# A change to a kernel

A Trainium2 kernel in raw Bass. Each change is traced through the code before it is run; then its result is given, and at the end why.

## The inputs

From the reference program:

~~~python
D_MODEL = 1024
BATCH = 1
SEQ = 256
DEPTH = 4
CTX_LEN = 256
GRID_W = 64
N_MIXERS = 3
EPS = 1e-6
NA_HEADS = 16
NA_HEAD_DIM = D_MODEL // NA_HEADS
NA_KH = 8
NA_KW = 16
NA_SCALE = NA_HEAD_DIM ** -0.5
RET_HEADS = 4
RET_QK_DIM = D_MODEL // RET_HEADS
RET_V_DIM = 2 * D_MODEL // RET_HEADS
RET_CHUNK = 128
ROPE_BASE = 10000.0
CONV_WIDTH = 31
FFN_HIDDEN = 2816
FFN_CONV_WIDTH = 3
N_NA_LAYERS = (DEPTH + 2) // 3
N_RET_LAYERS = (DEPTH + 1) // 3
N_CONV_LAYERS = DEPTH // 3
kernel_name = 'hybrid_na_retnet_conformer_dit'
F32 = jnp.float32
_drawn_inputs = setup_inputs
def setup_inputs(seed: int = 0) -> dict:
    key = jax.random.key(seed)
    ks = iter(jax.random.split(key, 48))
    D = D_MODEL
    def nrm(shape, scale):
        return jax.random.normal(next(ks), shape, F32) * scale
    base_logit = jnp.log(jnp.power(2.0, 5.0 + jnp.arange(RET_HEADS, dtype=F32)) - 1.0)
    return {
        'x': nrm((BATCH, SEQ, D), 1.0),
        'c': nrm((BATCH, D), 1.0),
        'ctx': nrm((BATCH, CTX_LEN, D), 1.0),
        'c_ctx': nrm((D,), 1.0),
        'ada_w': nrm((DEPTH, D, 6 * D), D ** -0.5),
        'ada_b': nrm((DEPTH, 6 * D), 0.02),
        'norm_mix': 1.0 + nrm((DEPTH, D), 0.1),
        'norm_ffn': 1.0 + nrm((DEPTH, D), 0.1),
        'na_w_qkv': nrm((N_NA_LAYERS, D, 3 * D), D ** -0.5),
        'na_w_o': nrm((N_NA_LAYERS, D, D), D ** -0.5),
        'na_q_gain': 1.0 + nrm((N_NA_LAYERS, NA_HEAD_DIM), 0.1),
        'na_k_gain': 1.0 + nrm((N_NA_LAYERS, NA_HEAD_DIM), 0.1),
        'na_rpb': nrm((N_NA_LAYERS, NA_HEADS, 2 * NA_KH - 1, 2 * NA_KW - 1), 0.1),
        'ret_w_q': nrm((N_RET_LAYERS, D, RET_HEADS * RET_QK_DIM), D ** -0.5),
        'ret_w_k': nrm((N_RET_LAYERS, D, RET_HEADS * RET_QK_DIM), D ** -0.5),
        'ret_w_v': nrm((N_RET_LAYERS, D, RET_HEADS * RET_V_DIM), D ** -0.5),
        'ret_w_g': nrm((N_RET_LAYERS, D, RET_HEADS * RET_V_DIM), D ** -0.5),
        'ret_w_o': nrm((N_RET_LAYERS, RET_HEADS * RET_V_DIM, D), (RET_HEADS * RET_V_DIM) ** -0.5),
        'ret_gn_gain': 1.0 + nrm((N_RET_LAYERS, RET_HEADS * RET_V_DIM), 0.1),
        'ret_decay_logit': base_logit + nrm((N_RET_LAYERS, 2, RET_HEADS), 0.1),
        'cv_w_pw1': nrm((N_CONV_LAYERS, D, 2 * D), D ** -0.5),
        'cv_b_pw1': nrm((N_CONV_LAYERS, 2 * D), 0.02),
        'cv_w_dw': nrm((N_CONV_LAYERS, CONV_WIDTH, D), CONV_WIDTH ** -0.5),
        'cv_b_dw': nrm((N_CONV_LAYERS, D), 0.02),
        'cv_ln_g': 1.0 + nrm((N_CONV_LAYERS, D), 0.1),
        'cv_ln_b': nrm((N_CONV_LAYERS, D), 0.02),
        'cv_w_pw2': nrm((N_CONV_LAYERS, D, D), D ** -0.5),
        'cv_b_pw2': nrm((N_CONV_LAYERS, D), 0.02),
        'ffn_w_up': nrm((DEPTH, D, 2 * FFN_HIDDEN), D ** -0.5),
        'ffn_w_dw': nrm((DEPTH, FFN_CONV_WIDTH, FFN_HIDDEN), FFN_CONV_WIDTH ** -0.5),
        'ffn_b_dw': nrm((DEPTH, FFN_HIDDEN), 0.02),
        'ffn_w_down': nrm((DEPTH, FFN_HIDDEN, D), FFN_HIDDEN ** -0.5),
    }
def setup_inputs(seed=0):
    import zlib
    import numpy as np
    out = dict(_drawn_inputs(seed))
    spreads = {}
    factors = {'na_q_gain': 4.091,
     'na_k_gain': 4.361,
     'na_rpb': 8.0,
     'cv_b_pw1': 8.0,
     'cv_b_dw': 8.0,
     'cv_ln_b': 8.0,
     'cv_b_pw2': 6.909,
     'ffn_b_dw': 3.375}
    for name, (base, spread) in spreads.items():
        noise = np.random.default_rng([zlib.crc32(name.encode()), seed]).standard_normal(out[name].shape)
        drawn = base * np.exp(spread * noise) if base else spread * noise
        out[name] = __import__('jax').numpy.asarray(drawn.astype(out[name].dtype))
    for name, factor in factors.items():
        out[name] = (out[name] * factor).astype(out[name].dtype)
    return out
~~~

## The kernel

This version passes the check below. Parts that the changes do not touch are left out, as marked.

~~~python
from contextlib import ExitStack
import numpy as np
import concourse.bass as bass
from concourse import mybir
F32 = mybir.dt.float32
F32R = mybir.dt.float32r
ALU = mybir.AluOpType
ACT = mybir.ActivationFunctionType
AX = mybir.AxisListType.X
P = 128
D = 1024
C = D // P
CTX = 256
SEQ = 256
T = CTX + SEQ
# ... lines 16 to 20 left out
CT = slice(0, CTX)
XT = slice(CTX, T)
NA_HEADS = 16
# ... lines 24 to 49 left out
MODS = 6 * D // P
FIRST_SLICES = 4
ADA_FIRST = FIRST_SLICES
# ... lines 53 to 62 stand in the diff
HALVED = (0, 2, 1, 1, 1, 2, 1, 0)
V_BANKS = (6, 7, 0, 1), (2, 3, 4, 5)
QKV_BANKS = (0, 1, 2, 3), (4, 5, 6, 7)
FAR = 1e30
class Step:
    def __init__(self, first, per=0, i=0):
        self.first, self.per, self.i = first, per, i
# ... lines 70 to 72 left out
    def ahead(self, k):
        return Step(self.first + k, self.per, self.i)
# ... lines 75 to 77 left out
    for layer in range(DEPTH):
# ... lines 79 to 143 left out
def build(nc, x, ada, weights, ada_in, ada_bias, gain, na_gain, rpb, na_mask, rope, decay, dist, gn_gain,
# ... lines 145 to 147 left out
    with ctx:
# ... lines 149 to 162 left out
        total = sb("total", [P, T])
        square = sb("square", [P, 2, T])
# ... lines 165 to 170 stand in the diff
        bias_ada = sb("bias_ada", [P, DEPTH, 6 * C])
# ... lines 172 to 182 left out
        one = sb("one", [P, P])
# ... lines 184 to 186 left out
        eps = sb("eps", [P, 1])
# ... lines 188 to 247 left out
        cond_ready = sem("cond_ready")
# ... lines 249 to 271 left out
        last_squared = sem("last_squared")
# ... lines 273 to 276 left out
        norm_summed = sem("norm_summed")
        ctx_made = sem("ctx_made")
        ctx_added = sem("ctx_added")
        norm_root = sem("norm_root")
        token_rstd = sem("token_rstd")
        norm_diagonal = sem("norm_diagonal")
        norm_rstd = sem("norm_rstd")
        scale_ready = sem("scale_ready")
        norm_scaled = sem("norm_scaled")
        h_hi = sem("h_hi")
        h_ready = sem("h_ready")
# ... lines 288 to 379 left out
        def upto(r, tok):
            return 2 * r + 1 if tok == CT or r == 2 * DEPTH - 1 else 2 * r + 2
# ... lines 382 to 388 left out
        def spread_bank(r, tok):
            return bank[7 if HALVED[r] and tok == XT else 5]
        def streams(tok):
            return 2 if tok == ALL else 1
        def shared(n):
            return ALONE <= n < IN_SLICES or any(p["hosts"] and p["cond_up"] <= n < p["cond_down"] for p in layers)
        def shared_before(n):
            return sum(shared(q) for q in range(n))
        def weighed(n):
            return 2 * (n + 1) - shared_before(n + 1)
# ... lines 399 to 404 stand in the diff
            return sum(len(qkv_blocks(q, n)) for q in range(0, layer, 3) for n in range(4)) \
                + sum(len(qkv_blocks(layer, n)) for n in range(y))
        def halves(tok):
            return ((1, XT),) if tok == XT else ((0, CT), (1, XT))
        FIRST_CONSTS = [(identity, ident), (ones, one)]
# ... lines 410 to 425 left out
        def _(sp):
# ... lines 427 to 458 left out
            for layer, p in enumerate(layers):
                done = 0
                if layer % 3 == 2:
                    refill_and_shift(p)
                    done = 2 * C
# ... lines 464 to 472 left out
        def _(pool):
# ... lines 474 to 481 left out
            def scale_weights(n, per=0, i=0):
                pool.wait_ge(cond_weighed, weighed(n) + per * i)
                w = cond_w[:, n % COND_SLOTS, :]
                g.tensor_tensor(w, w, cond[:, 0, :], ALU.mult).then_inc(cond_scaled, 1)
# ... lines 486 to 496 left out
            def pairs_staged(layer):
# ... lines 498 to 500 left out
                else:
                    pool.wait_ge(norm_summed, 2)
                    pool.wait_ge(ada_rows_made, 4)
                some = NA_HEADS // 2
                for half in range(2):
                    if half:
                        pool.wait_ge(rel_ready, 2 * j + 1)
                    for par in range(2):
                        for a in range(6):
                            at = (j * NA_HEADS + some * half) * RPB_H * RPB_W + (a + 5 - par) * RPB_W - 48
# ... lines 511 to 531 stand in the diff
                    if b < 2:
                        pool.wait_ge(inverted, h.u0 // 2 + n // 2 + 1)
                        g.tensor_scalar(prob[n % 6][:, CT], prob[n % 6][:, CT], rinv[:, n // 2 % 4, par:par + 1], None,
                                        ALU.mult).then_inc(narrow_scaled, 1)
                pool.wait_ge(p_turned, h.u0 + h.n)
            g.memset(csilu[:, :, :], 0.0).then_inc(c_ready, 1)
            g.memset(eps[:, :], EPS).then_inc(c_ready, 1)
# ... lines 539 to 544 left out
            for layer, p in enumerate(layers):
# ... lines 546 to 567 left out
                else:
                    pool.wait_ge(norm_summed, upto(r, XT))
                    g.dma_start(quad_in[:, :], quad).then_inc(quad_loaded, 16)
                    g.memset(U[:, :, :, 0:CONV_PAD], 0.0).then_inc(pads_cleared, 1)
                    g.memset(U[:, :, :, CTX + CONV_PAD:], 0.0).then_inc(pads_cleared, 1)
                    pool.wait_ge(pads_cleared, 2)
# ... lines 574 to 579 stand in the diff
                                        quad_one.unsqueeze(1).to_broadcast([P, 4 * QUADS[c], QUAD]),
                                        quad_in[:, diagonals].unsqueeze(2).to_broadcast([P, 4 * QUADS[c], QUAD]), ALU.mult)\
# ... lines 582 to 607 left out
        def _(pe):
            t = nc.tensor
            def idle_products(count, b=7):
                for n in range(count):
                    t.transpose(bank[b][:, 0:P], ident[:, :], ident[:, :])
# ... lines 613 to 620 left out
            def tile(index, static, groups, hi, lo, tok, ready=None):
                pe.wait_ge(tile_free, index + 1)
                dst, k, count = bank[static % 4], 0, sum(n for _, n in groups)
# ... lines 624 to 632 left out
            def two_tiles(index, steps, tok, ready):
                pe.wait_ge(tile_free, index + len(steps))
                pe.wait_ge(lo_split, steps[-1].n + 1)
                for k in range(C):
                    pe.wait_ge(h_ready, ready + k + 1)
# ... lines 638 to 642 left out
            def three_tiles(index, steps, ready, r):
# ... lines 644 to 649 left out
                pe.wait_ge(lo_split, steps[1].n + 1)
                for k in range(C):
                    pe.wait_ge(h_ready, ready + k + 1)
# ... lines 653 to 662 stand in the diff
                for k in range(C):
                    pe.wait_ge(h_ready, ready + C + k + 1)
                    for m in range(2):
                        last = three(bank[m][:, XT], steps[m], slice(P * k, P * k + P), Hhi[:, k, XT],
# ... lines 667 to 670 left out
            def last_halves(index, tiles, groups, hi, lo, r):
# ... lines 672 to 681 left out
                done = 0
                for m in tiles:
# ... lines 684 to 692 stand in the diff
                            k, done = k + 1, done + 1
                        last.then_inc(weights_used, 1)
            def ada_product(dst, k, moving):
                j = k % 4
# ... lines 697 to 702 stand in the diff
                             start=b == blocks[0], stop=False)
                pe.wait_ge(last_squared, upto(r, tok))
                for b in blocks:
                    last = t.matmul(bank[4][:, 2 * b:2 * b + 2], last_square[:, P * b:P * b + P], one[:, 0:2],
                                    start=False, stop=b == blocks[-1])
                last.then_inc(norm_summed, streams(tok))
            def first_norm_sum():
                for n, (done, c) in enumerate(((first_added, 3), (first_added_too, 7))):
                    pe.wait_ge(done, 3)
# ... lines 712 to 714 left out
                last.then_inc(norm_summed, 2)
            def first_slice(nth):
                if nth:
                    pe.wait_ge(rows_copied, nth)
                for k in range(C):
                    if k % 2 == 0:
                        pe.wait_ge(first_ada[4 * nth + k // 2], 16)
                    last = ada_product(bank[6], k, ada_raw[:, 4 * nth + k // 2, 512 * (k % 2):512 * (k % 2) + 512])
                last.then_inc(ada_rows_made, 1)
            def first_cols(nth):
# ... lines 725 to 727 left out
                for q in range(4):
# ... lines 729 to 735 stand in the diff
                for i, peeled_off in peeled(pe, count // 2):
                    for y in range(2):
                        for b in range(TB):
                            if not peeled_off:
                                pe.wait_ge(tile_free, tile0 + b + 1 + TB * (y - 1) + 2 * TB * i)
                            elif V_BANKS[y][b] < 4:
# ... lines 742 to 752 left out
            def na(layer, p):
# ... lines 754 to 794 left out
                def by_streams():
                    pe.wait_ge(tile_free, tile0 + 2)
                    for k in range(C):
                        if k % 2 == 0:
                            pe.wait_ge(lo_split, p["mix"] + k // 2 + 1)
                        pe.wait_ge(h_ready, p["mix_ready"] + k + 1)
# ... lines 801 to 808 stand in the diff
                        last = chunk_products(0, k, (2, 3))
# ... lines 810 to 829 left out
                def scores(n):
                    i, par, b = h.units[n]
                    keys = CT if b < 2 else ALL
                    half = slice(64 * par, 64 * par + 64)
# ... lines 834 to 891 left out
            def retention(p):
# ... lines 893 to 899 left out
                def scores(h):
                    for kb in range(TB):
# ... lines 902 to 905 left out
                        dst = bank[kb][:, :] if kb < 2 else bank[2][:, CTX * (kb - 2):CTX * (kb - 1)]
# ... lines 907 to 953 left out
            def conv(p):
                def gated(c):
                    steps = [Step(p["mix"] + 2 * c + m) for m in range(2)]
# ... lines 957 to 1005 left out
                t.matmul(bank[3][:, :], one[:, :], ln_rest, start=True, stop=True).then_inc(ln_rest_spread, 1)
                pe.wait_ge(ln_diagonal, 1)
                t.matmul(bank[4][:, :], one[:, :], diagonal[:, :], start=True, stop=True).then_inc(ln_spread, 1)
# ... lines 1009 to 1016 left out
            def ffn(layer, p):
                last_layer = layer == DEPTH - 1
                tok = XT if last_layer else ALL
# ... lines 1020 to 1028 stand in the diff
                        two_tiles(p["up_tile"], steps[:2], tok, p["ffn_ready"])
                    elif first:
                        three_tiles(p["up_tile"], steps[:3], p["ffn_ready"], r)
                    for m in range(4):
                        if not (first and m < (2 if last_layer else 3)):
                            tile(p["up_tile"] + m + 4 * i, m, [(steps[m], C)], Hhi, Hlo, tok)
# ... lines 1035 to 1042 left out
            for r in range(2):
                for k in range(C):
                    last = t.matmul(bank[2 * r + k // 4][:, P * (k % 4):P * (k % 4 + 1)],
                                    csilu[:, k, r:r + 1].to_broadcast([P, P]), ident[:, :], start=True, stop=True)
# ... lines 1047 to 1056 stand in the diff
                if layer % 3 == 0:
                    na(layer, p)
                elif layer % 3 == 1:
# ... lines 1060 to 1064 left out
        def _(act):
# ... lines 1066 to 1069 left out
            def split(st):
                st = st.ahead(LEAD)
                if not isinstance(st.n, int) or st.n < n_groups:
                    split_group(st)
# ... lines 1074 to 1076 left out
            def sum_products(n, per=0, i=0):
                nth = shared_before(n)
                act.wait_ge(cond_scaled, nth + 1 + per * i)
                w = cond_w[:, n % COND_SLOTS, :]
                a.activation(w, w, ACT.Copy, accum_out=cond_sum[:, n % COND_SLOTS, 0:1]).then_inc(cond_summed, 1)
            def reload(n, end, per=0, i=0):
                if n + COND_SLOTS < end:
                    if shared(n):
                        act.wait_ge(cond_summed, shared_before(n) + 1 + per * i)
                    else:
                        act.wait_ge(cond_weighed, weighed(n) + per * i)
                    load_weights(n + COND_SLOTS, per, i)
            def square_last(r, tok):
# ... lines 1090 to 1092 left out
                    act.wait_ge(tile_free, FREE0 + residual_end(r))
# ... lines 1094 to 1099 stand in the diff
            def high(r, half, first, end):
                k0 = 2 * C * r + (C * half if r < 2 * DEPTH - 1 else 0)
                hs = XT if half else CT
                for c in range(first, end):
                    act.wait_ge(norm_scaled, k0 + c + 1)
# ... lines 1105 to 1129 stand in the diff
                last_layer = layer == DEPTH - 1
# ... lines 1131 to 1143 left out
                def placed(y):
                    part = 1 - y // 2
                    tok = XT if len(qkv_blocks(layer, y)) == 2 else ALL
                    for c in range(4):
                        act.wait_ge(qk_turned, 4 * (4 * j + y) + c + 1)
                        a.activation(QK[:, C * part + 4 * (y % 2) + c, tok], bank[QKV_BANKS[y % 2][c]][:, tok], ACT.Copy,
                                     scale=qk_gain[:, j, part:part + 1]).then_inc(qk_placed, 1)
                def evict_v(y):
                    act.wait_ge(weights_used, p["v"] + 4 * y + 4)
                    for b in range(2, TB):
                        a.activation(V[:, b, 512 * y:512 * (y + 1)], bank[QKV_BANKS[y][b]][:, :], ACT.Copy)\
# ... lines 1155 to 1165 stand in the diff
                    for n in range(COND_SLOTS):
# ... lines 1167 to 1200 left out
                def exponentials(n):
# ... lines 1202 to 1206 left out
                    a.activation(prob[n % 6][:, keys], bank[n % 4][:, keys], ACT.Exp, bias=peak[:, n % 4:n % 4 + 1],
                                 scale=1.0 if b < 2 else -1.0, accum_out=psum_p[:, n // 2 % 4, par:par + 1]).then_inc(exped, 1)
# ... lines 1209 to 1222 left out
                        split(Step(p["v"] + 8 - late + LATE_SPLITS.index(s)))
                a.preload_act_table(ACT.Sqrt)
                for m in range(C if last_layer else C - 2):
                    split(Step(p["o"] + m))
                    if layer == 0 and 1 <= m <= IN_OUT:
                        reload(IN_SLICES + m - 1, p["cond_end"])
            def retention(p):
                act.wait_ge(weights_used, p["mix"])
                act.dma_start(cos_sin[:, :, :], rope).then_inc(cos_loaded, 16)
                act.dma_start(cvf, cv_filter).then_inc(cos_loaded, 16)
# ... lines 1233 to 1236 left out
                a.activation(small[:, 1, :], small[:, 0, :], ACT.Exp, scale=-1.0).then_inc(lg_step, 1)
                act.wait_ge(lg_step, 3)
                a.activation(small[:, 2, :], small[:, 1, :], ACT.Ln, bias=1.0).then_inc(lg_step, 1)
                def decays(h):
                    act.wait_ge(dist_loaded, 16 * (h + 1))
                    for way in range(2):
                        lg = log_gamma[:, RET_HEADS * way + h:RET_HEADS * way + h + 1]
                        a.activation(decay_t[:, way, :], decay_t[:, way, :], ACT.Exp, scale=lg).then_inc(decayed, 1)
# ... lines 1245 to 1262 left out
                for h in range(RET_HEADS):
# ... lines 1264 to 1270 left out
                    a.activation(sd4[:, :], mv[:, :, 1], ACT.Sqrt, bias=eps[:, :]).then_inc(gn_root, 1)
# ... lines 1272 to 1286 left out
                a.preload_act_table(ACT.Sqrt)
# ... lines 1288 to 1303 stand in the diff
                    if c >= 2:
# ... lines 1305 to 1312 stand in the diff
                        w = cvf[:, c, tap:tap + 1]
                        if n == 0:
                            if c >= 2:
                                act.wait_ge(taps_summed, c - 1)
                            a.activation(pooled[:, k, :].rearrange("p (s n) -> p s n", s=2), window, ACT.Copy, scale=w)\
# ... lines 1318 to 1322 left out
                        a.activation(products[:, i % PRODUCTS, :].rearrange("p (s n) -> p s n", s=2), window, ACT.Copy,
                                     scale=w).then_inc(product_made, 1)
# ... lines 1325 to 1335 left out
                for c in range(C):
                    act.wait_ge(ln_scaled, c + 1)
                    a.activation(hb[:, c % 2, :], hb[:, c % 2, :], ACT.Silu, bias=cvb[:, 4, c:c + 1],
                                 scale=cvb[:, 3, c:c + 1]).then_inc(ln_silu, 1)
# ... lines 1340 to 1342 left out
                a.preload_act_table(ACT.Sqrt)
                for m in range(1, C - 2):
                    split(Step(p["o"] + m))
# ... lines 1346 to 1352 stand in the diff
                for i in bodies(act, FC // 2):
                    for m in range(4):
# ... lines 1355 to 1357 left out
                        if m % 2 == 0:
                            a.activation(cv[:, k, tok], cv[:, k, tok], ACT.Gelu_apprx_tanh).then_inc(gelu_done, 1)
# ... lines 1360 to 1390 left out
            def first_high(c):
                for half, hs in halves(ALL):
                    act.wait_ge(norm_scaled, 2 * c + half + 1)
                    a.activation(Hhi[:, c, hs], ring[(2 * c + half) % 4][:, hs], ACT.Identity,
                                 bias=mod[:, 0, c, half:half + 1]).then_inc(h_hi, 1)
# ... lines 1396 to 1422 left out
        def _(dve):
# ... lines 1424 to 1428 left out
            def split(st):
                st = st.ahead(LEAD)
                if not isinstance(st.n, int) or st.n < n_groups:
                    split_group(st)
            mod_slices = mod[:, :, :, :].rearrange("p l c s -> p (l c) s")
            bias_slices = bias_ada[:, :, :].rearrange("p l c -> p (l c)")
            def weigh(n, scratch, per=0, i=0, follows=True):
                slot = n % COND_SLOTS
                dve.wait_ge(cond_loaded[slot], 16 * (n // COND_SLOTS + 1) + 16 * (per // COND_SLOTS) * i)
                if follows:
                    cond_store(n - COND_SLOTS, per, i)
                    dve.wait_ge(mod_ready, 4 * ADA_FIRST + n - COND_SLOTS + 1 + per * i)
                w = cond_w[:, slot, :]
                first = weighed(n - 1) if n else 0
                for q, r in enumerate((1,) if shared(n) else (0, 1)):
                    if first + q:
                        dve.wait_ge(cond_weighed, first + q + per * i)
                    last = v.scalar_tensor_tensor(scratch, w, 1.0, cond[:, r, :],
                                                  ALU.mult, ALU.mult, accum_out=cond_sum[:, slot, r:r + 1])
                    last.then_inc(cond_weighed, 1)
# ... lines 1449 to 1457 left out
            def cond_flush(end):
                for n in range(end - COND_SLOTS, end):
                    cond_store(n)
# ... lines 1461 to 1473 stand in the diff
                v.scalar_tensor_tensor(scale[:, part, :, :],
                                       mod[:, layer % 2, C * (3 * part + 1):C * (3 * part + 2), :],
                                       1.0, gains[:, layer, part, :].unsqueeze(2).to_broadcast([P, C, 2]),
                                       ALU.add, ALU.mult).then_inc(scale_ready, 1)
                dve.wait_ge(scale_ready, r + 1)
            def normed_chunks(r, half, first, end):
                layer, part = r // 2, r % 2
                hs = XT if half else CT
                ready = layers[layer]["ffn_ready" if part else "mix_ready"]
                ready += C * half if r < 2 * DEPTH - 1 else 0
                def low(c):
                    dve.wait_ge(h_hi, ready + c + 1)
                    v.scalar_tensor_tensor(Hlo[:, c, hs], ring[c % 4][:, hs],
                                           mod[:, layer % 2, 3 * C * part + c, half:half + 1],
                                           Hhi[:, c, hs].bitcast(F32), ALU.add, ALU.subtract).then_inc(h_ready, 1)
                if first == 0:
                    dve.wait_ge(norm_rstd, upto(r, XT if half else CT))
                for c in range(first, end):
# ... lines 1492 to 1502 stand in the diff
                normed_chunks(r, 1, 0, C)
            def first_store(nth):
# ... lines 1505 to 1516 left out
                done = scale_ready if nth == FIRST_SLICES - 1 else first_scaled
# ... lines 1518 to 1521 left out
            def first_chunk(c, between=()):
                for half, hs in halves(ALL):
# ... lines 1524 to 1526 left out
                    v.scalar_tensor_tensor(ring[n % 4][:, hs], X[:, c, hs], scale[:, 0, c, half:half + 1],
                                           spread_bank(0, ALL)[:, hs], ALU.mult, ALU.mult).then_inc(norm_scaled, 1)
                for st in between:
                    split(st)
                for half, hs in halves(ALL):
                    n = 2 * c + half
                    dve.wait_ge(h_hi, n + 1)
                    v.scalar_tensor_tensor(Hlo[:, c, hs], ring[n % 4][:, hs], mod[:, 0, c, half:half + 1],
                                           Hhi[:, c, hs].bitcast(F32), ALU.add, ALU.subtract).then_inc(h_ready, 1)
            def norm_halves(r, tiles, add_half, following):
# ... lines 1537 to 1542 left out
                invert_root(r, CT)
# ... lines 1544 to 1557 stand in the diff
                normed_chunks(r, 1, 0, C)
            def add_half(layer, part):
                def add(m, src, half, hs, done):
                    v.scalar_tensor_tensor(X[:, m, hs], src[:, hs], mod[:, layer % 2, C * (3 * part + 2) + m, half:half + 1],
                                           X[:, m, hs], ALU.mult, ALU.add).then_inc(done, 1)
                return add
            def residual(layer, part, src, m, tok):
                for half, hs in halves(tok):
                    gate = mod[:, layer % 2, bass.ds(C * (3 * part + 2) + m, 1), half]
# ... lines 1567 to 1590 left out
            def na(layer, p):
                j = layer // 3
                last_layer = layer == DEPTH - 1
                scratch = hb[:, :, :].rearrange("p k t -> p (k t)")
                def by_heads(rows):
                    return rows.rearrange("p (h d) -> p h d", d=NA_HD)
                def normed_rows(y):
# ... lines 1598 to 1604 left out
                    v.reciprocal(roots, roots).then_inc(qk_rstd, 1)
# ... lines 1606 to 1611 left out
                def evict_v(y):
# ... lines 1613 to 1615 left out
                    dve.wait_ge(v_made, 4 * j + 2 * y + 2)
# ... lines 1617 to 1624 stand in the diff
                for y in range(4):
                    normed_rows(y)
                    for quarter in range(4):
                        split(Step(p["mix"] + 4 * (y + 1) + quarter))
                        hosts(y + 1, quarter)
# ... lines 1630 to 1638 left out
                def peaks(n):
# ... lines 1640 to 1642 left out
                    if b >= 2:
                        at = CTX + (2 * i + par) * 6 * GRID_W + (2 * GRID_W if b == 2 else 0)
                        bias = bass.AP(rel_flat[:, :].tensor, rel_flat[:, :].offset,
# ... lines 1646 to 1670 left out
                def out_low(n):
                    i, stream = h.ends[n]
                    hs = XT if stream else CT
# ... lines 1674 to 1778 left out
            def conv(p):
# ... lines 1780 to 1792 left out
                def gate(c):
                    k = c % 2
                    dve.wait_ge(glu_sigmoid, c + 1)
                    if c >= 2:
                        dve.wait_ge(u_shifted[k], COPIES * (c // 2))
                    pair = glu_s[:, k, :].rearrange("p (s n) -> p s n", s=2)
                    v.scalar_tensor_tensor(U[:, k, :, inside], bank[2 * k][:, :].rearrange("p (s n) -> p s n", s=2),
                                           cvb[:, 0, c:c + 1], pair, ALU.add, ALU.mult).then_inc(tile_free, 1)
# ... lines 1801 to 1809 stand in the diff
                    for n, tap in enumerate(taps):
                        w = cvf[:, c, tap:tap + 1]
                        acc = sums[n % 2]
                        if n < 2:
                            v.tensor_scalar(acc, U[:, k, :, tap:tap + CTX], w, None, ALU.mult).then_inc(tap_done, 1)
                        else:
                            dve.wait_ge(tap_done, done + n - 1)
# ... lines 1817 to 1824 stand in the diff
                            add_pe_taps(c - 1)
                    if c == C - 2:
# ... lines 1827 to 1832 stand in the diff
                split(steps[0])
# ... lines 1834 to 1839 left out
                v.tensor_scalar(ln_shift, bank[0][:, :], -1.0, cvb[:, 2, C - 1:C], ALU.mult, ALU.add).then_inc(ln_shifted, 1)
                for c in range(5, C - 1):
# ... lines 1842 to 1844 left out
                    v.tensor_tensor(root[:, :], root[:, :], LN_SQUARES[c], ALU.add).then_inc(ln_added_too, 1)
                dve.wait_ge(ln_added, 3)
                dve.wait_ge(ln_added_too, 2)
                v.tensor_tensor(root[:, :], root[:, :], total[:, :], ALU.add).then_inc(ln_added_too, 1)
# ... lines 1849 to 1875 left out
                def low(c):
                    dve.wait_ge(h_hi, p["o_ready"] + c + 1)
                    v.tensor_tensor(Hlo[:, c, :], hb[:, c % 2, :], Hhi[:, c, :].bitcast(F32), ALU.subtract)\
                        .then_inc(h_ready, 1)
# ... lines 1880 to 1902 left out
                def add(c, src, half, hs, done):
# ... lines 1904 to 1907 left out
                    dve.wait_ge(cv_y, c + 2 * half + 1)
                    add_half(2, 0)(c, glu_s[:, c % 2, :], half, hs, done)
                norm_halves(5, (C - 2, C - 1), add, [Step(p["o"] + C - 2 + n) for n in range(2)])
            def ffn(layer, p):
# ... lines 1912 to 1914 left out
                for i, first in peeled(dve, FC // 2):
# ... lines 1916 to 1921 stand in the diff
                            c3 = cv[:, k, :].rearrange("p (s n) -> p s n", s=2)[:, s0:2, :]
                            f = fff[:, layer, bass.ds(j, 1), :]
                            dve.wait_ge(g_ready, FC * layer + k + 1 + 2 * i)
                            v.tensor_scalar(c3, u3, f[:, 0, 1:2], f[:, 0, 3:4], ALU.mult, ALU.add).then_inc(ffn_tap, 1)
                            dve.wait_ge(ffn_tap, 2 * FC * layer + 2 * k + 1 + 4 * i)
                            v.scalar_tensor_tensor(c3[:, :, 1:], u3[:, :, :-1], f[:, 0, 0:1], c3[:, :, 1:],
                                                   ALU.mult, ALU.add).then_inc(ffn_tap, 1)
# ... lines 1929 to 1935 stand in the diff
                                .then_inc(tile_free, 1)
# ... lines 1937 to 1997 left out
    for layer in range(DEPTH):
# ... lines 1999 to 2022 left out
        first = max(0, CONV_W // 2 - 2 * QUADS[c])
# ... lines 2024 to 2040 left out
    ahead, back = u - P - p, p + 3 * P - u
# ... lines 2042 to 2081 left out
~~~

## The check

Each version is built for the chip and then run in the instruction-level simulator with its race detector on. The run must end, and the outputs must be finite and agree with the reference within bounds. A version can fail by a data race, a semaphore race, a deadlock, NaN or inf, wrong values, a read of memory that it has not written, or a refusal by the build. The simulator fills memory that was never written with NaN and refuses most reads of bytes that still belong to an earlier tile.

## Change 1, to the kernel above

~~~diff
--- before.py
+++ after.py
@@ -53,10 +53,11 @@
 QUAD = P // 4
 COND_SLOTS = 3
 PER_LAP = 3
-IN_SLICES = 4 * 5
-IN_OUT = 4
+HOSTED = ((0, 0, 0, 0), (0, 1, 1, 1), (1, 1, 1, 0), (1, 1, 1, 1), (1, 1, 1, 1), (1, 1, 1, 1))
+IN_SLICES = sum(map(sum, HOSTED))
+IN_OUT = 6
 IN_MIX = IN_SLICES + IN_OUT
-ALONE = 2
+ALONE = sum(HOSTED[1]) + sum(HOSTED[2])
 V_LATE = 2
 LATE_SPLITS = (5, 9)
 IN_DOWN = ((0, 0, 1, 1) + tuple(range(2, 21)), tuple(g for g in range(20) if g % 4 != 3))
@@ -165,6 +166,7 @@
         root = sb("root", [P, T])
         last_square = root
         diagonal = root
+        rstd = root
         token_root = sb("token_root", [P, 2 * TB])
         mod = sb("mod", [P, 2, 6 * C, 2])
         scale = sb("scale", [P, 2, C, 2])
@@ -399,6 +401,9 @@
         def in_down(layer, group):
             p = layers[layer]
             return [p["cond_down"] + q for q, g in enumerate(IN_DOWN[layer > 0]) if g == group] if p["hosts"] else []
+        def hosted_in(y, quarter):
+            first = sum(map(sum, HOSTED[:y])) + sum(HOSTED[y][:quarter])
+            return range(first, first + HOSTED[y][quarter])
         def qkv_blocks(layer, y):
             return (2, 3) if layer == DEPTH - 1 and y in (2, 3) else (0, 1, 2, 3)
         def qk_blocks_before(layer, y):
@@ -511,21 +516,17 @@
                             src = bass.AP(rpb.tensor, at, [[1, GRID_W], [RPB_H * RPB_W, some], [1, GRID_W]])
                             dst = rel_in[:, :, :].rearrange("p (h a) k -> p h a k", a=6)
                             g.dma_start(dst[64 * par:64 * par + 64, :, a, :], src).then_inc(rel_loaded, 16)
-                    if half and layer == 0:
-                        pool.wait_ge(cond_ready, 2)
-                        scale_weights(ALONE)
                     pool.wait_ge(rel_loaded, 16 * 12 * (2 * j + half + 1))
                     if half == 0:
                         pool.wait_ge(const_loaded, CONSTS_IN)
                     for q in range(some):
-                        if half and layer == 0 and q % 2 == 0:
-                            scale_weights(ALONE + 1 + q // 2)
                         last = g.tensor_tensor(rel[:, some * half + q, :, :], rel_in[:, 6 * q:6 * q + 6, ::-1],
                                                mask[:, None, :].to_broadcast([P, 6, GRID_W]), ALU.add)
                     last.then_inc(rel_ready, 1)
                 pool.wait_ge(rel_ready, 2 * j + 2)
                 if layer == 0:
-                    for n in range(ALONE + 1 + some // 2, IN_SLICES):
+                    pool.wait_ge(cond_ready, 2)
+                    for n in range(ALONE, IN_SLICES):
                         scale_weights(n)
                 h = Heads(layer)
                 for n, (i, par, b) in enumerate(h.units):
@@ -574,6 +575,7 @@
                     g.memset(shifted[3 * QUAD:P, (C - 1) % 2, :, :, SPAN - 1:SPAN], 0.0).then_inc(pads_cleared, 1)
                     pool.wait_ge(pads_cleared, 3)
                     pool.wait_ge(quad_loaded, 16)
+                    pool.wait_ge(h_ready, p["mix_ready"] + 2 * C)
                     for c in range(C):
                         diagonals = slice(DIAGONALS[c], DIAGONALS[c + 1])
                         g.tensor_tensor(taps_diagonal[:, diagonals, :],
@@ -653,10 +655,8 @@
                     for m in range(2):
                         three(bank[m][:, CT], steps[m], slice(P * k, P * k + P), Hhi[:, k, CT], Hlo[:, k, CT],
                               k == 0, k == C - 1)
-                    if r and k == 4:
+                    if k == 4:
                         norm_sum(r, XT)
-                    if r and k == 6:
-                        norm_spread(r, XT)
                 pe.wait_ge(tile_free, index + 3)
                 pe.wait_ge(lo_split, steps[2].n + 1)
                 third(CT)
@@ -684,9 +684,9 @@
                     k = 0
                     for st, n in groups[m]:
                         for q in range(n):
-                            if done == 5:
+                            if done == (5 if r % 2 else C):
                                 norm_sum(r, CT)
-                            if done == 10:
+                            if done == (10 if r % 2 else C + 5):
                                 norm_spread(r, CT)
                             last = three(bank[9 - m][:, XT], st, slice(P * q, P * q + P), hi[:, k, XT],
                                          lo[:, k, XT], k == 0, k == count - 1)
@@ -697,6 +697,12 @@
                 return t.matmul(dst[QUAD * j:QUAD * (j + 1), :], csilu[:, k, :], moving, start=k < 4, stop=k >= 4)
             def norm_sum(r, tok):
                 pe.wait_ge(sum_step, sum_first(r + 1) - (2 if tok == CT and HALVED[r] == 2 else 0))
+                if tok == XT:
+                    dst = spread_bank(r, XT)[:, XT]
+                    t.matmul(dst, one[:, :], total[:, XT], start=True, stop=False)
+                    pe.wait_ge(last_squared, upto(r, XT))
+                    t.matmul(dst, one[:, :], last_square[:, XT], start=False, stop=True).then_inc(norm_summed, 1)
+                    return
                 blocks = token_blocks(tok)
                 for b in blocks:
                     t.matmul(bank[4][:, 2 * b:2 * b + 2], total[:, P * b:P * b + P], one[:, 0:2],
@@ -729,7 +735,7 @@
                     last = t.transpose(bank[7][:, P * q:P * q + P], first_rows[:, P * q:P * q + P], ident[:, :])
                 last.then_inc(cols_made, 1)
             def norm_spread(r, tok):
-                pe.wait_ge(norm_diagonal, upto(r, tok))
+                pe.wait_ge(norm_diagonal, r + 1)
                 t.matmul(spread_bank(r, tok)[:, tok], one[:, :], diagonal[:, tok], start=True, stop=True)\
                     .then_inc(norm_rstd, streams(tok))
             def tokens_major(first, count, tile0):
@@ -801,8 +807,6 @@
                         chunk_products(0, k, (0, 1))
                         if k == 4:
                             norm_sum(2 * layer, XT)
-                        if k == 6:
-                            norm_spread(2 * layer, XT)
                     pe.wait_ge(tile_free, tile0 + 4)
                     for k in range(C):
                         pe.wait_ge(h_ready, p["mix_ready"] + C + k + 1)
@@ -1020,9 +1024,7 @@
                 r = 2 * layer + 1
                 if last_layer:
                     norm_sum(r, tok)
-                    idle_products(8)
-                    norm_spread(r, tok)
-                    idle_products(10)
+                    idle_products(18)
                 for i, first in peeled(pe, FC // 2):
                     steps = [Step(p["up"] + m, 4, i) for m in range(4)]
                     if first and last_layer:
@@ -1047,10 +1049,8 @@
                 last.then_inc(cond_spread, 1)
             idle_products(6)
             first_norm_sum()
-            idle_products(10)
+            first_slice(0)
             norm_spread(0, ALL)
-            first_slice(0)
-            idle_products(6)
             first_cols(0)
             pe.wait_ge(cond_ready, 2)
             for layer, p in enumerate(layers):
@@ -1094,6 +1094,10 @@
                 a.activation(last_square[:, tok], X[:, C - 1, tok], ACT.Square).then_inc(last_squared, streams(tok))
             def root_of_norm(r, tok):
                 act.wait_ge(norm_summed, upto(r, tok))
+                if tok == XT:
+                    a.activation(rstd[:, XT], spread_bank(r, XT)[:, XT], ACT.Sqrt, bias=eps[:, :], scale=1.0 / D)\
+                        .then_inc(norm_root, 1)
+                    return
                 cols = slice(2 * token_blocks(tok)[0], 2 * token_blocks(tok)[-1] + 2)
                 a.activation(token_root[:, cols], bank[4][:, cols], ACT.Sqrt, bias=eps[:, :], scale=1.0 / D)\
                     .then_inc(norm_root, streams(tok))
@@ -1105,25 +1109,30 @@
                     a.activation(Hhi[:, c, hs], ring[c % 4][:, hs], ACT.Identity,
                                  bias=mod[:, r // 2 % 2, 3 * C * (r % 2) + c, half:half + 1]).then_inc(h_hi, 1)
             def norm_apply(r, following):
+                table = ACT.Gelu_apprx_tanh if r % 2 else ACT.Sigmoid if r == 4 else None
                 if not HALVED[r]:
                     square_last(r, XT)
                     root_of_norm(r, XT)
+                    a.preload_act_table(table)
                     high(r, 1, 0, C)
                     return
                 if r % 2:
                     split(following[0])
                 square_last(r, CT)
                 root_of_norm(r, CT)
-                high(r, 0, 0, 2)
+                high(r, 0, 0, 4 if r % 2 else 2)
                 if r % 2 == 0:
                     split(following[0])
+                    high(r, 0, 2, 4)
                 square_last(r, XT)
-                high(r, 0, 2, 5)
+                high(r, 0, 4, 6)
                 split(following[1])
-                high(r, 0, 5, C)
+                high(r, 0, 6, C)
                 for st in following[2:]:
                     split(st)
                 root_of_norm(r, XT)
+                if table:
+                    a.preload_act_table(table)
                 high(r, 1, 0, C)
             def na(layer, p):
                 j = layer // 3
@@ -1155,11 +1164,11 @@
                             .then_inc(v_made, 1)
                 def hosts(y, quarter):
                     if layer == 0:
-                        n = 4 * (y - 1) + quarter
-                        if n > ALONE:
-                            sum_products(n - 1)
-                        if n:
-                            reload(n - 1, p["cond_end"])
+                        for n in hosted_in(y, quarter):
+                            if n > ALONE:
+                                sum_products(n - 1)
+                            if n:
+                                reload(n - 1, p["cond_end"])
                 if layer:
                     a.preload_act_table(ACT.Sqrt)
                 else:
@@ -1288,16 +1297,19 @@
                 for m in range(2 * C - 2):
                     split(Step(p["o"] + m))
             def conv(p):
-                a.preload_act_table(ACT.Sigmoid)
                 act.wait_ge(cos_loaded, 32)
                 for c in range(C):
                     k = c % 2
                     steps = [Step(p["mix"] + 2 * c + m) for m in range(2)]
+                    if c == 0:
+                        split(steps[0])
                     act.wait_ge(weights_used, steps[1].n + 1)
                     a.activation(glu_s[:, k, :], bank[2 * k + 1][:, :], ACT.Sigmoid,
                                  bias=cvb[:, 1, c:c + 1]).then_inc(glu_sigmoid, 1)
-                    if c < 2 or c == C - 1:
+                    if c == C - 1:
                         split(steps[0])
+                    if c == 0:
+                        split(steps[1])
                     act.wait_ge(tile_free, FREE0 + p["mix_tile"] + 2 * c + 1)
                     if c == 0:
                         act.wait_ge(pads_cleared, 2)
@@ -1305,8 +1317,10 @@
                         act.wait_ge(conv_done, c - 1)
                     for g, n in copies_by_act(c):
                         shift_copy(act, c, g, n)
-                    if c < C - 1:
-                        for m in range(1 if c < 2 else 0, 2):
+                    if c == 0:
+                        split(steps[1].ahead(1))
+                    elif c < C - 1:
+                        for m in range(1 if c == 1 else 0, 2):
                             split(steps[m])
                     for n, tap in enumerate(pool_taps[c]):
                         window = U[:, k, :, tap:tap + CTX]
@@ -1346,7 +1360,6 @@
             def ffn(layer, p):
                 last_layer = layer == DEPTH - 1
                 tok = XT if last_layer else ALL
-                a.preload_act_table(ACT.Gelu_apprx_tanh)
                 if layer and p["hosts"]:
                     for n in range(COND_SLOTS):
                         load_weights(p["cond_up"] + n)
@@ -1461,13 +1474,16 @@
             def invert_root(r, tok):
                 b0, b1 = token_blocks(tok)[0], token_blocks(tok)[-1] + 1
                 dve.wait_ge(norm_root, upto(r, tok))
+                if tok == XT:
+                    v.reciprocal(rstd[:, XT], rstd[:, XT]).then_inc(norm_rstd, 1)
+                    return
                 v.reciprocal(token_root[:, 2 * b0:2 * b1], token_root[:, 2 * b0:2 * b1])\
-                    .then_inc(token_rstd, streams(tok))
-                dve.wait_ge(token_rstd, upto(r, tok))
+                    .then_inc(token_rstd, 1)
+                dve.wait_ge(token_rstd, r + 1)
                 v.tensor_tensor(diagonal[:, tok].rearrange("p (b n) -> p b n", n=P),
                                 ident[:, None, :].to_broadcast([P, b1 - b0, P]),
                                 token_root[:, 2 * b0:2 * b1:2].unsqueeze(2).to_broadcast([P, b1 - b0, P]), ALU.mult)\
-                    .then_inc(norm_diagonal, streams(tok))
+                    .then_inc(norm_diagonal, 1)
             def norm_scale(r):
                 layer, part = r // 2, r % 2
                 dve.wait_ge(mod_ready, MODS * layer + (5 if part else 2) * C)
@@ -1492,11 +1508,11 @@
                     if c >= 4:
                         dve.wait_ge(h_ready, ready + c - 3)
                     v.scalar_tensor_tensor(ring[c % 4][:, hs], X[:, c, hs], scale[:, part, c, half:half + 1],
-                                           spread_bank(r, hs)[:, hs], ALU.mult, ALU.mult).then_inc(norm_scaled, 1)
-                    if c:
+                                           rstd[:, hs] if half else spread_bank(r, hs)[:, hs], ALU.mult, ALU.mult)\
+                        .then_inc(norm_scaled, 1)
+                    if c > first:
                         low(c - 1)
-                if end == C:
-                    low(C - 1)
+                low(end - 1)
             def norm_apply(r):
                 norm_scale(r)
                 invert_root(r, XT)
@@ -1544,14 +1560,14 @@
                 if len(tiles) == 2:
                     dve.wait_ge(weights_used, following[0].n + 1)
                     add_half(tiles[0], bank[7], 1, XT, tile_free)
-                normed_chunks(r, 0, 0, 2)
+                normed_chunks(r, 0, 0, 4 if r % 2 else 2)
                 if r % 2 == 0:
                     split(following[0])
+                    normed_chunks(r, 0, 2, 4)
                 dve.wait_ge(weights_used, following[1].n + 1)
                 add_half(tiles[-1], bank[6], 1, XT, tile_free)
-                normed_chunks(r, 0, 2, 6)
+                normed_chunks(r, 0, 4, C)
                 split(following[1])
-                normed_chunks(r, 0, 6, C)
                 for st in following[2:]:
                     split(st)
                 invert_root(r, XT)
@@ -1617,8 +1633,8 @@
                     dve.sem_inc(tile_free, 2)
                 def hosts(y, quarter):
                     if layer == 0:
-                        n = 4 * (y - 1) + quarter
-                        weigh(n, scratch, follows=n >= COND_SLOTS)
+                        for n in hosted_in(y, quarter):
+                            weigh(n, scratch, follows=n >= COND_SLOTS)
                 for q in range(1, 4):
                     split(Step(p["mix"] + q))
                 late = V_LATE if layer == 0 else 0
@@ -1801,9 +1817,9 @@
                 for c in range(C - 1):
                     k = c % 2
                     steps = [Step(p["mix"] + 2 * c + m) for m in range(2)]
-                    gate(c)
                     if c == 0:
                         split(steps[0])
+                    gate(c)
                     dve.wait_ge(tile_free, FREE0 + p["mix_tile"] + 2 * c + 1)
                     dve.sem_inc(tile_free, 1)
                     done, taps = taps_before[c], dve_taps[c]
@@ -1817,8 +1833,8 @@
                             v.scalar_tensor_tensor(z4[:, k, :, :] if n == len(taps) // 2 * 2 - 1 else acc,
                                                    U[:, k, :, tap:tap + CTX], w, acc, ALU.mult, ALU.add)\
                                 .then_inc(tap_done, 1)
-                        if n == (1 if c == 1 else 3) and c or n == 6:
-                            split(steps[1 if n == 6 else 0])
+                        if n == 3 and c != 1 or n == 6 and c:
+                            split(steps[1 if n == 6 or c == 0 else 0])
                         if n == 2 and c == 2:
                             add_pe_taps(0)
                         if n == 8 and c > 1:
@@ -1827,6 +1843,8 @@
                         gate(C - 1)
                     dve.wait_ge(tap_done, done + len(taps))
                     v.tensor_tensor(odd[:, k, :], odd[:, k, :], bank[4][:, :], ALU.add).then_inc(tap_done, 1)
+                    if c == 0:
+                        split(steps[1].ahead(1))
                 dve.wait_ge(tile_free, FREE0 + p["mix_tile"] + 2 * C - 1)
                 dve.sem_inc(tile_free, 1)
                 steps = [Step(p["mix"] + 2 * C - 2 + m) for m in range(2)]
@@ -1916,6 +1934,8 @@
                     for m in range(4):
                         st = Step(p["up"] + m, 4, i)
                         k, j = m // 2, m // 2 + 2 * i
+                        if first and m == 0:
+                            split(st)
                         dve.wait_ge(weights_used, st.n + 1)
                         if m % 2 == 0:
                             u3 = bank[m][:, :].rearrange("p (s n) -> p s n", s=2)[:, s0:2, :]
@@ -1929,7 +1949,8 @@
                             dve.wait_ge(ffn_tap, 2 * FC * layer + 2 * k + 2 + 4 * i)
                             v.scalar_tensor_tensor(c3[:, :, :-1], u3[:, :, 1:], f[:, 0, 2:3], c3[:, :, :-1],
                                                    ALU.mult, ALU.add).then_inc(tile_free, 1)
-                            split(st)
+                            if not (first and m == 0):
+                                split(st)
                         else:
                             dve.wait_ge(gelu_done, FC * layer + k + 1 + 2 * i)
                             v.tensor_tensor(cv[:, k, tok], cv[:, k, tok], bank[m][:, tok], ALU.mult)\
~~~

### Trace

1. Hunks in order.
 - Constants: `HOSTED`, `IN_SLICES`, `IN_OUT` 4 to 6, `ALONE` 2 to a sum.
 - `rstd = root` is a third alias of `root`. `hosted_in` is new.
 - Pool: scaling of shared slices moves after both `rel` halves. A wait on `h_ready` is added before `taps_diagonal`.
 - PE: `norm_sum` for XT goes into `spread_bank(r, XT)` (bank 7, or 5 for r = 7). `norm_spread` for XT is removed, and `norm_diagonal` is waited at `r + 1`. `last_halves` moves its sum and spread. The start-up order changes.
 - ACT: `root_of_norm` XT writes `rstd`, `high` segments change, preloads move, `hosts` uses `hosted_in`, and conv splits move.
 - DVE: `invert_root` XT is a reciprocal that increments `norm_rstd`. `normed_chunks` closes each segment with `low(end - 1)`. Segments, `hosts`, conv and FFN splits move.

2. The constants by hand. The rows of `HOSTED` sum to 0, 3, 3, 4, 4, 4, so `IN_SLICES` = 18 (before, 20). `IN_MIX` = 18 + 6 = 24, as before 20 + 4 = 24. `ALONE` = 6. `hosted_in(1, 1)` gives slice 0, `hosted_in(2, 3)` is empty, `hosted_in(3, 0)` gives 6, and `hosted_in(5, 3)` gives 17. Every slice from 0 to 17 is hosted once.

3. Are the counters consistent at `ALONE` = 6? On ACT, n = 7 runs `sum_products(6)`, the first shared slice. Pool runs `range(ALONE, IN_SLICES)`, 6 to 17, each behind `cond_weighed`. `weighed(5)` = 12 and `weighed(6)` = 14 − 1 = 13. These agree with two increments per lone slice and one per shared slice. Pool's `cond_ready` wait is kept, only moved.

4. Norm semaphores. `norm_diagonal` and `token_rstd` get one increment for r = 0 (ALL) and one per CT half for r = 1 to 6, so `r + 1` is met exactly. For r = 1, `norm_rstd` gets one from PE (CT, to 3) and one from DVE (XT, to 4), against waits at 3 and 4. DVE waits at 3 in the CT half before issuing its own increment, so the two sources cannot be confused. r = 7 reaches 15 = `upto(7, XT)`.

5. Does `rstd` overwrite live bytes? ACT writes `root[:, XT]` after `norm_summed`, which the second matmul raises. That matmul is the last reader of `last_square`, and the tensor engine page says matmuls complete in program order. DVE reads `rstd` until the XT chunks end. ACT cannot go past `high(r, 1, 0, C)` before those `norm_scaled` increments, and PE needs `h_ready`. In conv, Pool is held by `pool.wait_ge(h_ready, p["mix_ready"] + 2 * C)`. Which other Pool or DMA destinations alias `root` stands in omitted lines.

6. Bank 7 under `norm_sum`. It was read by `add_half(tiles[0], bank[7], 1, XT, tile_free)`. The sum waits on `sum_step` and on `last_squared`, whose ACT instruction follows a `tile_free` wait on `residual_end(r)`. Both operands, `one` and `total`/`root`, are SBUF and the output is PSUM, 256 columns, within one bank. ACT reads PSUM and writes SBUF, which is legal.

7. Could the new segments lock ACT against DVE? Odd r: DVE runs chunks 0 to 3 including `low(3)`, and ACT has `high(r, 0, 0, 4)` before `square_last(r, XT)`. Even r: 2, a split, then 2 more on both engines. `low(end - 1)` and `if c > first` do each chunk once: (0,2) gives 0, 1; (2,4) gives 2, 3; (4,8) gives 4 to 7. The order holds. For even r the single tile has more than 13 products if it spans the FFN's 22 groups, so `C + 5` is reached; the call itself is omitted.

8. Now the consumer of `IN_OUT` that the diff does not touch, in ACT's `na`:
 `for m in range(C if last_layer else C - 2):`
 `if layer == 0 and 1 <= m <= IN_OUT: reload(IN_SLICES + m - 1, p["cond_end"])`.
 With C = 8 and layer 0, m runs 0 to 5.
 - Before, IN_OUT = 4: m = 1 to 4 gives `reload(20)` to `reload(23)`, loading slices 23 to 26.
 - After, IN_OUT = 6: m = 1 to 5 gives `reload(18)` to `reload(22)`, loading slices 21 to 25. m = 6 would give `reload(23)`, but the range ends at 5.

9. Is `reload(23)` issued anywhere else? The line after that loop is `def retention(p):`, so there is no tail. `norm_apply` has none. At the head of ACT's `ffn` the fresh loads stand under `if layer and p["hosts"]`, which is false in layer 0. The FFN lap body has three omitted lines, but the diff leaves them alone, and in the passing code slice 26 was already loaded by m = 4. A lap that also reloaded 23 would load slot 2 twice and upset its count. The base index `cond_up` most plausibly equals `IN_MIX` = 24 in both versions.

10. Is slice 26 needed? `reload` is bounded by `n + COND_SLOTS < end`. The slices of layer 0 come to 24 + 3 × 11 laps + 23 entries of `IN_DOWN[0]` = 80. This equals 32 remaining columns of layer 0 plus 48 of the next, so `cond_end` is 80 and 26 is well inside.

11. Consequence. Slice 26 uses slot 26 % 3 = 2. `weigh` waits `cond_loaded[2]` ≥ 16 × (26 // 3 + 1) = 144. Loads into slot 2 are slices 2, 5, 8, 11, 14, 17, 20, 23: eight, giving 128. The next load into slot 2 is slice 29, by `reload(26)`. That waits on `cond_summed` for 26, which needs `cond_scaled` from Pool, which needs `cond_weighed` from DVE, which is stuck at 144. The ring closes across DVE, Pool and ACT on every schedule.

12. Remaining places. At start-up, `first_slice(0)` precedes `norm_spread(0, ALL)`; it needs only DMA, and the spread needs what `first_norm_sum` already released. The conv and FFN split reorderings appear paired on ACT and DVE (steps 0, 1, then one ahead). No fault emerges there.

13. Weighing. The norm rework holds on the printed lines. The missing `reload(23)` is certain and independent of timing, and it comes in the first lap of layer 0's FFN. The forecast is a hang: DVE waits for slice 26 for ever, and the other engines wait on DVE.

Verdict before the run: it deadlocks (chance of passing: 6 in 100).

### Result

The version deadlocked.

~~~text
DeadlockException: Deadlock detected!
simulate(): machine quiescent with 41 timeline(s) still parked — deadlock:
  core 0 I-14183: parked on SemWait { wait: SyncWait { sync_type: semaphore, id: 121, ant_name: Some("cond_loaded2"), wait_mode: sem_ge_imm, wait_value: Some(144), wait_reg: None }, receive_overhead_ns: 11 }
  core 0 I-17496: parked on SemWait { wait: SyncWait { sync_type: semaphore, id: 139, ant_name: Some("weights_used"), wait_mode: sem_ge_reg, wait_value: None, wait_reg: Some("SP_tmp_152") }, receive_overhead_ns: 0 }
  core 0 I-17563: parked on SemWait { wait: SyncWait { sync_type: semaphore, id: 140, ant_name: Some("tile_free"), wait_mode: sem_ge_reg, wait_value: None, wait_reg: Some("Activation_tmp_11518") }, receive_overhead_ns: 4 }
  core 0 I-3448: parked on SemWait { wait: SyncWait { sync_type: semaphore, id: 138, ant_name: Some("lo_split"), wait_mode: sem_ge_reg, wait_value: None, wait_reg: Some("PE_tmp_3444") }, receive_overhead_ns: 29 }
~~~

## Trying a fix

Steps 8 to 11 found this fault: the message's `cond_loaded2` wait for 144 is `weigh(26)`, while eight loads of slot 2 give 128. `IN_OUT` = 6 needs six lagged reloads and the loop issues five. The ninth load, `reload(23)`, belongs after that loop.

~~~diff
--- before.py
+++ after.py
@@ -1236,4 +1236,6 @@
                     if layer == 0 and 1 <= m <= IN_OUT:
                         reload(IN_SLICES + m - 1, p["cond_end"])
+                if layer == 0:
+                    reload(IN_MIX - 1, p["cond_end"])
             def retention(p):
                 act.wait_ge(weights_used, p["mix"])
~~~

`IN_MIX - 1` is 23, so slice 26 is loaded and `cond_loaded2` reaches 144 in slice order. The new wait is for `weighed(23)`; DVE stood at slice 26, so it had weighed 23, likely in its own output loop before the norm. If that weighing came after a norm step that needs ACT, a new hang would follow. A race over the `rstd` alias or a count in the retimed conv splits may also have been hidden. Chance of passing: 77 in 100.

The patched version passed the check.

The run confirms that the ninth slot 2 load was all that the check still lacked; the patched version was not run on a chip. The patch cures the fault and keeps `IN_OUT` = 6. ACT now waits for the weighing of 23 before it leaves `na`, as that load requires. That DVE weighs 23 in its output loop was a guess at left-out lines. Reloading `IN_SLICES + m` for `m < IN_OUT` inside the loop is another place, untested.

## Why change 1 failed

Each slice that `weigh` waits for needs its own load, issued on a path that does not wait for that weighing. Here the load of slice 26 is the call `reload(23)`, and a bound such as `IN_OUT` counts only as far as the loop around it runs. The rule comes from the code's arithmetic and the message. In the passing kernel the bound was 4, inside the loop, so m = 4 issued the last call of the series from base 20.

A chip would be harmed as well: the Trainium skill's page on debugging hangs names unsatisfiable semaphore waits as a cause of hangs (not run).

The trace in hindsight. The forecast was right. Steps 8 and 11 decided it, and both recount correctly.

Step 6 is false, as an account of what guards bank 7, in "The sum waits on `sum_step` and on `last_squared`": the `start=True` matmul into `dst` is issued before the `last_squared` wait. In `three_tiles` the `sum_step` wait and the wait for `h_ready` of chunk 4 stand ahead of that matmul. In the rounds with two tiles, DVE raises that count after `add_half(tiles[0], bank[7], …)`.

Step 12 is false in "it needs only DMA": `ada_product` also reads `csilu[:, k, :]`, already used by earlier PE products.

Step 9 counts three left-out lines in the FFN lap body, but lines 1360 to 1390 are left out too and may hold more of it. Its `cond_up` = 24 was a guess, which the pass with `reload(IN_MIX - 1, …)` supports. Step 11's load of slice 20, `reload(17)`, rests on left-out lines. The pass of the patched version supports the norm and split reorderings under the simulator.

To carry over. When a change resizes a constant that gates calls inside a loop, check every unchanged use of it against the loop's own range, and list which buffer loads are still issued before the wait that counts them.
